# A change to a kernel

A Trainium2 kernel in Tile. Each change is traced through the code before it is run; then its result is given, and at the end why.

## The inputs

From the reference program:

~~~python
D_MODEL = 1024
BATCH = 1
SEQ = 512
DEPTH = 2
N_A_LAYERS = DEPTH // 2
N_B_LAYERS = DEPTH - N_A_LAYERS
EPS = 1e-6
PLE_DIM = 256
D_FF = ((8 * D_MODEL // 3 + 255) // 256) * 256
A_KEY_DIM = 128
A_HEADS = D_MODEL // A_KEY_DIM
A_VAL_DIM = D_MODEL // A_HEADS
A_WIDTH = A_HEADS * A_KEY_DIM
A_CHUNK = 64
B_HEADS = 16
B_NOPE = 128
B_ROPE = 64
B_VDIM = 128
B_Q_LORA = 512
B_KV_LORA = 256
Q_BLOCK = 128
ROPE_THETA = 10000.0
kernel_name = 'yoco_hgrn2_mla_macaron_ple'
_drawn_inputs = setup_inputs
def setup_inputs(seed: int = 0) -> dict:
    key = jax.random.key(seed)
    ks = jax.random.split(key, 24)
    f32 = jnp.float32
    def w(k, shape, fan_in):
        return jax.random.normal(k, shape, f32) * (fan_in ** -0.5)
    def gain(k, shape):
        return 1.0 + 0.02 * jax.random.normal(k, shape, f32)
    offset = jax.random.randint(ks[2], (BATCH, 1), 0, 1024, dtype=jnp.int32)
    positions = offset + jnp.arange(SEQ, dtype=jnp.int32)[None, :]
    return {
        'x': jax.random.normal(ks[0], (BATCH, SEQ, D_MODEL), f32),
        'p': jax.random.normal(ks[1], (DEPTH, BATCH, SEQ, PLE_DIM), f32),
        'positions': positions,
        'norm_gains': gain(ks[3], (DEPTH, 4, D_MODEL)),
        'ffn_w_in': w(ks[4], (DEPTH, 2, D_MODEL, 2 * D_FF), D_MODEL),
        'ffn_w_out': w(ks[5], (DEPTH, 2, D_FF, D_MODEL), D_FF),
        'ple_w_gate': w(ks[6], (DEPTH, D_MODEL, D_MODEL), D_MODEL),
        'ple_w_in': w(ks[7], (DEPTH, PLE_DIM, D_MODEL), PLE_DIM),
        'a_w_in': w(ks[8], (N_A_LAYERS, D_MODEL, 4 * A_WIDTH), D_MODEL),
        'a_lb_logits': 0.1 * jax.random.normal(ks[9], (N_A_LAYERS + 1, A_WIDTH), f32),
        'a_out_gain': gain(ks[10], (N_A_LAYERS, A_VAL_DIM)),
        'a_w_out': w(ks[11], (N_A_LAYERS, A_WIDTH, D_MODEL), A_WIDTH),
        'kv_norm_in': gain(ks[12], (D_MODEL,)),
        'kv_w_down': w(ks[13], (D_MODEL, B_KV_LORA + B_ROPE), D_MODEL),
        'kv_latent_norm': gain(ks[14], (B_KV_LORA,)),
        'kv_w_up': w(ks[15], (B_KV_LORA, B_HEADS * (B_NOPE + B_VDIM)), B_KV_LORA),
        'b_w_dq': w(ks[16], (N_B_LAYERS, D_MODEL, B_Q_LORA), D_MODEL),
        'b_q_norm': gain(ks[17], (N_B_LAYERS, B_Q_LORA)),
        'b_w_uq': w(ks[18], (N_B_LAYERS, B_Q_LORA, B_HEADS * (B_NOPE + B_ROPE)), B_Q_LORA),
        'b_w_out': w(ks[19], (N_B_LAYERS, B_HEADS * B_VDIM, D_MODEL), B_HEADS * B_VDIM),
        'final_norm': gain(ks[20], (D_MODEL,)),
    }
def setup_inputs(seed=0):
    import zlib
    import numpy as np
    out = dict(_drawn_inputs(seed))
    spreads = {}
    factors = {'a_out_gain': 5.632,
     'kv_norm_in': 8.0,
     'kv_latent_norm': 8.0,
     'b_q_norm': 8.0,
     'final_norm': 2.949}
    for name, (base, spread) in spreads.items():
        noise = np.random.default_rng([zlib.crc32(name.encode()), seed]).standard_normal(out[name].shape)
        drawn = base * np.exp(spread * noise) if base else spread * noise
        out[name] = __import__('jax').numpy.asarray(drawn.astype(out[name].dtype))
    for name, factor in factors.items():
        out[name] = (out[name] * factor).astype(out[name].dtype)
    return out
~~~

## The kernel

This version passes the check below. Parts that the changes do not touch are left out, as marked.

~~~python
from contextlib import ExitStack
import numpy as np
import concourse.bass as bass
import concourse.tile as tile
from concourse import mybir
from concourse._compat import with_exitstack
F32 = mybir.dt.float32
F32R = mybir.dt.float32r
I32 = mybir.dt.int32
AF = mybir.ActivationFunctionType
ALU = mybir.AluOpType
AX = mybir.AxisListType
P = 128
T = 512
NT = T // P
D = 1024
KC = D // P
DFF = 2816
NF = DFF // P
NH = NF // 2
A_HEADS = 8
B_HEADS = 16
EPS = 1e-6
WB = 8
STEPS = [1, 4, 16]
MASKED = -(2.0 ** 100)
MAGIC = 12582912.0
TWO_PI_1 = 6.28125
TWO_PI_2 = float(np.float32(2.0 * np.pi - 6.28125).view(np.uint32).__and__(np.uint32(0xFFFFF000)).view(np.float32))
TWO_PI_3 = float(np.float32(2.0 * np.pi - 6.28125 - TWO_PI_2))
PI_LOW = float(np.nextafter(np.float32(np.pi), np.float32(0)))
V_GAIN = 0
V_KVIN = 64
V_FIN = 72
V_LAT = 80
V_QN = 82
V_AOUT = 86
V_LB = 87
V_N = 103
C_ID = 0
C_J = 128
C_MASK = 256
C_FREQ = 768
C_SIGN = 769
C_N = 770
@with_exitstack
def kernel_body(
    ctx: ExitStack,
    tc: tile.TileContext,
    xT: bass.AP,
    pT: bass.AP,
    pos: bass.AP,
    wall: bass.AP,
    vec: bass.AP,
    cst: bass.AP,
    msk: bass.AP,
    outT: bass.AP,
):
    nc = tc.nc
    act, dve, pool, pe = nc.scalar, nc.vector, nc.gpsimd, nc.tensor
    cpool = ctx.enter_context(tc.tile_pool(name="cpool", bufs=1))
    wpool = ctx.enter_context(tc.tile_pool(name="wpool", bufs=1))
    spool = ctx.enter_context(tc.tile_pool(name="spool", bufs=1))
    tpool = ctx.enter_context(tc.tile_pool(name="tpool", bufs=1))
    qpool = ctx.enter_context(tc.tile_pool(name="qpool", bufs=1))
    psum = ctx.enter_context(tc.tile_pool(name="psum", bufs=1, space=bass.MemoryType.PSUM))
    count = [0]
    def name(s):
        count[0] += 1
        return f"{s}{count[0]}"
    def slot(s="s", dt=F32, tag="s"):
        return spool.tile([P, T], dt, tag=tag, bufs=BUFS[tag], name=name(s))
    def tiny(n=4):
        return tpool.tile([P, n], F32, tag="t", bufs=40, name=name("t"))
    def mm_bank():
        return psum.tile([P, T], F32, tag="mm", bufs=4, name=name("mm"))
    def aux_bank():
        return psum.tile([P, T], F32, tag="aux", bufs=4, name=name("aux"))
    BUFS = {"s": 38, "v": 9, "r": 14, "o": 8, "p": 6, "b": 4}
    FETCH_OFF = 200
    EV_OFF = 400
    vc = cpool.tile([P, V_N], F32, name="vc")
    cs = cpool.tile([P, C_N], F32, name="cs")
    ident = cs[:, C_ID : C_ID + P]
    mhalf = cpool.tile([P, NT], F32, name="mhalf")
    dve.memset(mhalf, -0.5)
    ones = cpool.tile([P, 1], F32, name="ones")
    dve.memset(ones, 1.0)
    jmat = cs[:, C_J : C_J + P]
    stream = {"n": 0, "tiles": 0, "ready": [], "now": None}
    def soon(n):
        return tc.high_priority(offset=n)
    def fetch(pieces=1):
        i = stream["tiles"]
        stream["tiles"] += 1
        raw = wpool.tile([P, WB * P], F32, tag="raw", bufs=3, name=name("raw"))
        nc.sync.dma_start(raw, wall[i])
        hi = wpool.tile([P, WB * P], F32R, tag="whi", bufs=3, name=name("whi"))
        lo = wpool.tile([P, WB * P], F32R, tag="wlo", bufs=3, name=name("wlo"))
        n = WB * P // pieces
        for p in range(pieces):
            s = slice(p * n, (p + 1) * n)
            act.copy(hi[:, s], raw[:, s])
            dve.tensor_tensor(out=lo[:, s], in0=raw[:, s], in1=hi[:, s].bitcast(F32), op=ALU.subtract)
        stream["ready"].append((hi, lo))
    def block(n=1):
        j = stream["n"] % WB
        if j == 0:
            if not stream["ready"]:
                with soon(FETCH_OFF if stream["tiles"] > 8 else 0):
                    fetch()
            stream["now"] = stream["ready"].pop(0)
        assert j + n <= WB
        stream["n"] += n
        s = slice(j * P, (j + n) * P)
        return tuple(w[:, s] for w in stream["now"])
    def mm3(out, a, b, first, last):
        pe.matmul(out, a[0], b[0], start=first, stop=False)
        pe.matmul(out, a[0], b[1], start=False, stop=False)
        pe.matmul(out, a[1], b[0], start=False, stop=last)
    def chain(rhs):
        ps = mm_bank()
        n = len(rhs)
        for k in range(n):
            mm3(ps, block(), rhs[k], k == 0, k == n - 1)
        return ps
    def split(src, scale=None, tag="s"):
        hi, lo = slot("hi", F32R, tag), slot("lo", F32R, tag)
        if scale is None:
            act.copy(hi, src)
            dve.tensor_tensor(out=lo, in0=src, in1=hi.bitcast(F32), op=ALU.subtract)
        else:
            act.activation(hi, src, AF.Copy, scale=scale)
            dve.scalar_tensor_tensor(
                out=lo, in0=src, scalar=scale, in1=hi.bitcast(F32), op0=ALU.mult, op1=ALU.subtract
            )
        return hi, lo
    class Stats:
        def __init__(self, n):
            self.n, self.acc, self.seen = n, None, 0
        def add(self, src):
            self.seen += 1
            sq = slot("sq", F32, "r")
            act.activation(sq, src, AF.Square)
            if self.acc is None:
                self.acc = sq
            else:
                eng = dve if self.seen == self.n else pool
                eng.tensor_tensor(out=self.acc, in0=self.acc, in1=sq, op=ALU.add)
        def sums(self):
            return column_sums(self.acc)
        def columns(self, sums=None):
            v, r = tiny(), tiny()
            dve.tensor_scalar(
                out=v, in0=self.sums() if sums is None else sums, scalar1=1.0 / (self.n * P), scalar2=EPS, op0=ALU.mult, op1=ALU.add
            )
            pool.tensor_tensor(out=r, in0=v, in1=mhalf, op=ALU.pow)
            return r
    def column_dots(*srcs):
        pt = aux_bank()
        for j in range(NT):
            for i, src in enumerate(srcs):
                pe.matmul(
                    pt[:, j : j + 1], src[:, j * P : (j + 1) * P], ones[:, 0:1],
                    start=i == 0, stop=i == len(srcs) - 1,
                )
        return pt[:, 0:NT]
    def column_sums(src):
        pt = aux_bank()
        for j in range(NT):
            pe.transpose(pt[:, j * P : (j + 1) * P], src[:, j * P : (j + 1) * P], ident)
        r = tiny()
        dve.tensor_reduce(out=r, in_=pt.rearrange("p (j q) -> p j q", j=NT), axis=AX.X, op=ALU.add)
        return r
    def spread(r):
        pb = aux_bank()
        for j in range(NT):
            pe.transpose(pb[:, j * P : (j + 1) * P], r[:, j : j + 1].to_broadcast([P, P]), ident)
        return pb
    def rows(stats, sums=None):
        r = stats.columns(sums)
        pb = spread(r)
        rb = slot("rb", F32, "b")
        act.copy(rb, pb)
        return r, rb
    x = [slot("x") for _ in range(KC)]
    def load(c):
        nc.sync.dma_start(x[c], xT[c * P : (c + 1) * P, :])
    def gain(col, c):
        return vc[:, col + c : col + c + 1]
    def ffn(xg, rb, post, beside=None, primed=()):
        primed = list(primed)
        for half in range(2):
            hidden = []
            for f in range(NH):
                pg, pu = (primed.pop(0) if primed else chain(xg) for _ in range(2))
                g = slot("g", F32, "r")
                dve.tensor_tensor(out=g, in0=pg, in1=rb, op=ALU.mult)
                act.activation(g, g, AF.Silu)
                pool.tensor_tensor(out=g, in0=g, in1=rb, op=ALU.mult)
                dve.tensor_tensor(out=g, in0=pu, in1=g, op=ALU.mult)
                hidden.append(split(g, None, "o" if f < 4 else "v" if f < 8 else "s"))
                if half == 1 and f == 5 and beside is not None:
                    beside()
            for m in range(KC):
                po = chain(hidden)
                dve.scalar_tensor_tensor(
                    out=x[m], in0=po, scalar=0.5, in1=x[m], op0=ALU.mult, op1=ALU.add
                )
                if half == 1:
                    post(m)
    class Next:
        def __init__(self, cols, stats=True):
            self.cols = cols
            self.xg = [[] for _ in cols]
            self.stats = Stats(KC)
        def __call__(self, m):
            for i, col in enumerate(self.cols):
                self.xg[i].append(split(x[m], gain(col, m)))
            self.stats.add(x[m])
    def gcol(layer, i):
        return V_GAIN + (layer * 4 + i) * KC
    def bounds():
        lbt = tpool.tile([P, 6 * A_HEADS], F32, tag="lb", bufs=1, name="lbt")
        lg0 = vc[:, V_LB : V_LB + A_HEADS]
        lg1 = vc[:, V_LB + A_HEADS : V_LB + 2 * A_HEADS]
        part = [lbt[:, i * A_HEADS : (i + 1) * A_HEADS] for i in range(6)]
        dve.tensor_tensor(out=part[0], in0=lg0, in1=lg1, op=ALU.max)
        dve.tensor_tensor(out=part[1], in0=lg0, in1=part[0], op=ALU.subtract)
        dve.tensor_tensor(out=part[2], in0=lg1, in1=part[0], op=ALU.subtract)
        act.activation(lbt[:, 3 * A_HEADS : 5 * A_HEADS], lbt[:, A_HEADS : 3 * A_HEADS], AF.Exp)
        dve.tensor_tensor(out=part[5], in0=part[3], in1=part[4], op=ALU.add)
        dve.reciprocal(part[0], part[5])
        dve.tensor_tensor(out=part[1], in0=part[3], in1=part[0], op=ALU.mult)
        dve.tensor_scalar(out=part[2], in0=part[1], scalar1=-1.0, scalar2=1.0, op0=ALU.mult, op1=ALU.add)
        return part[1], part[2]
    def hgrn(xg, stats, lower, upper, post):
        rt, rb = rows(stats)
        mk = slot("mk", I32)
        nc.scalar.dma_start(mk[:, 0 : 96 * len(STEPS)], msk)
        outs = [None] * A_HEADS
        place = [(0, 0), (1, 0), (2, 0), (1, 384)]
        def values(p):
            w = [block(2) for _ in range(KC)]
            tiles = []
            for i in range(2):
                pv = mm_bank()
                with soon(EV_OFF):
                    hi, lo = slot("vhi", F32R, "v"), slot("vlo", F32R, "v")
                for n in range(2):
                    j = 2 * i + n
                    cols = slice(256 * n, 256 * n + 256)
                    for k in range(KC):
                        xs = tuple(a[:, j * P : (j + 1) * P] for a in xg[k])
                        mm3(pv[:, cols], xs, w[k], k == 0, k == KC - 1)
                    with soon(EV_OFF):
                        act.activation(hi[:, cols], pv[:, cols], AF.Copy, scale=rt[:, j : j + 1])
                        dve.scalar_tensor_tensor(
                            out=lo[:, cols], in0=pv[:, cols], scalar=rt[:, j : j + 1], in1=hi[:, cols].bitcast(F32),
                            op0=ALU.mult, op1=ALU.subtract,
                        )
                tiles.append((hi, lo))
            return [
                [
                    tuple(a[:, 256 * (j % 2) + P * e : 256 * (j % 2) + P * e + P] for a in tiles[j // 2])
                    for j in range(NT)
                ]
                for e in range(2)
            ]
        def keys(h):
            pf = chain(xg)
            pq = chain(xg)
            with soon(EV_OFF):
                f, k, q, run = slot("f"), slot("k"), slot("q"), slot("T")
                dve.tensor_tensor(out=f, in0=pf, in1=rb, op=ALU.mult)
                dve.scalar_tensor_tensor(
                    out=q, in0=pq, scalar=float(P) ** -0.5, in1=rb, op0=ALU.mult, op1=ALU.mult
                )
                act.activation(k, f, AF.Sigmoid, scale=-1.0)
                act.activation(f, f, AF.Sigmoid)
                pool.tensor_scalar(
                    out=f, in0=f, scalar1=upper[:, h : h + 1], scalar2=lower[:, h : h + 1], op0=ALU.mult, op1=ALU.add
                )
                pool.tensor_scalar(out=k, in0=k, scalar1=upper[:, h : h + 1], scalar2=1.0, op0=ALU.mult, op1=ALU.mult)
                decay, at = [], 0
                def room(n, c):
                    nonlocal at
                    at += n
                    return run[:, at - n : at].rearrange("p (b c) -> p b c", c=c)
# ... lines 290 to 307 left out
        def recur(res, f, k, q, decay, v):
# ... lines 309 to 317 left out
            qq = qpool.tile([P, 2 * T], F32, tag="qq", bufs=2, name=name("qq"))
# ... lines 319 to 371 left out
            def double(t, m):
                nb = T // (2 * m)
                qd = q.rearrange("p (b h m) -> p b h m", h=2, m=m)
                kd = k.rearrange("p (b h m) -> p b h m", h=2, m=m)
                dve.tensor_tensor(
                    out=qd[:, :, 1, :], in0=qd[:, :, 1, :], in1=t[:, :, 0:1].to_broadcast([P, nb, m]), op=ALU.mult
                )
                pool.tensor_tensor(
                    out=kd[:, :, 0, :], in0=kd[:, :, 0, :], in1=t[:, :, 1:2].to_broadcast([P, nb, m]), op=ALU.mult
                )
# ... lines 382 to 432 left out
        def gate(h):
            pg = chain(xg)
            with soon(EV_OFF):
                g = slot("g", F32, "s")
                dve.tensor_tensor(out=g, in0=pg, in1=rb, op=ALU.mult)
                act.activation(g, g, AF.Sigmoid)
            return g
        def finish(h, o1, sg):
            dve.scalar_tensor_tensor(
                out=o1, in0=o1, scalar=vc[:, V_AOUT : V_AOUT + 1], in1=sg, op0=ALU.mult, op1=ALU.mult
            )
            outs[h] = split(o1, None, "o")
        def project(half):
            for m in range(KC):
                po = chain(outs[4 * half : 4 * half + 4])
                with soon(EV_OFF):
                    dve.tensor_tensor(out=x[m], in0=po, in1=x[m], op=ALU.add)
                    if half == 1:
                        post(m)
# ... lines 452 to 472 left out
        project(1)
    def embed(layer):
        pp = []
        for c in range(2):
            raw = slot("p", F32, "r")
            nc.scalar.dma_start(raw, pT[layer, c * P : (c + 1) * P, :])
            pp.append(split(raw, None, "p"))
        return pp
    def ple(xg, pp, rb, post, n=KC):
        emb = []
        for m in range(KC):
            ps = chain(pp)
            e = slot("e", F32, "o")
            act.copy(e, ps)
            emb.append(e)
        for m in range(n):
            pg = chain(xg)
            g = slot("g", F32, "s")
            dve.tensor_tensor(out=g, in0=pg, in1=rb, op=ALU.mult)
            act.activation(g, g, AF.Sigmoid)
            dve.tensor_tensor(out=g, in0=g, in1=emb[m], op=ALU.mult)
            dve.tensor_tensor(out=x[m], in0=x[m], in1=g, op=ALU.add)
            post(m)
        return emb
    def last(xg, pp, rb):
        scaled, stats, halves = [], Stats(KC - 1), []
        def post(m):
            stats.add(x[m])
            o = slot("xf")
            act.activation(o, x[m], AF.Copy, scale=gain(V_FIN, m))
            scaled.append(o)
        m = KC - 1
        emb = ple(xg, pp, rb, post, m)
        w = [block() for _ in range(KC)]
        half = T // 2
        for h in range(2):
            s = slice(h * half, (h + 1) * half)
            pg = mm_bank()
            for k in range(KC):
                mm3(pg[:, 0:half], w[k], tuple(a[:, s] for a in xg[k]), k == 0, k == KC - 1)
            g = slot("g", F32, "v")[:, 0:half]
            dve.tensor_tensor(out=g, in0=pg[:, 0:half], in1=rb[:, s], op=ALU.mult)
            act.activation(g, g, AF.Sigmoid)
            dve.tensor_tensor(out=g, in0=g, in1=emb[m][:, s], op=ALU.mult)
            dve.tensor_tensor(out=g, in0=x[m][:, s], in1=g, op=ALU.add)
            sq = slot("sq", F32, "r")[:, 0:half]
            act.activation(sq, g, AF.Square)
            sums = aux_bank()
            js = range(h * NT // 2, (h + 1) * NT // 2)
            for j in js:
                c = slice(j * P, (j + 1) * P)
                pe.matmul(sums[:, j : j + 1], stats.acc[:, c], ones, start=True, stop=False)
                pe.matmul(sums[:, j : j + 1], sq[:, c.start - s.start : c.stop - s.start], ones, start=False, stop=True)
            v, q = tiny(2), tiny(2)
            act.activation(v, sums[:, js[0] : js[-1] + 1], AF.Copy, scale=1.0 / D, bias=EPS)
            pool.tensor_tensor(out=q, in0=v, in1=mhalf[:, 0:2], op=ALU.pow)
            r = aux_bank()[:, 0:half]
            for n in range(2):
                pe.transpose(r[:, n * P : (n + 1) * P], q[:, n : n + 1].to_broadcast([P, P]), ident)
            halves.append((s, g, r))
        for s, g, r in halves:
            view = outT[:, s].rearrange("(i c p) t -> i p c t", c=2, p=P)
            for i in range(KC // 2):
                o = slot("o").rearrange("p (c t) -> p c t", c=2)
                for c in range(2):
                    n = 2 * i + c
                    if n == m:
                        dve.scalar_tensor_tensor(
                            out=o[:, c], in0=g, scalar=gain(V_FIN, m), in1=r, op0=ALU.mult, op1=ALU.mult
                        )
                    else:
                        dve.tensor_tensor(out=o[:, c], in0=scaled[n][:, s], in1=r, op=ALU.mult)
                nc.sync.dma_start(view[i], o)
    def rotary():
        pi_ = slot("pos", I32, "r")
        nc.scalar.dma_start(pi_, pos.to_broadcast([P, T]))
        pf = slot("posf", F32, "r")
        dve.tensor_copy(pf, pi_)
        ang = slot("ang", F32, "r")
        dve.tensor_scalar(
            out=ang, in0=pf, scalar1=cs[:, C_FREQ : C_FREQ + 1], scalar2=None, op0=ALU.mult
        )
        def nearest(src, unit):
            t, k = slot("t", F32, "r"), slot("k", F32, "r")
            dve.tensor_scalar(out=t, in0=src, scalar1=1.0 / unit, scalar2=MAGIC, op0=ALU.mult, op1=ALU.add)
            dve.tensor_scalar(out=k, in0=t, scalar1=-MAGIC, scalar2=unit, op0=ALU.add, op1=ALU.mult)
            return k
        kt = slot("kt", F32, "r")
        dve.tensor_scalar(out=kt, in0=ang, scalar1=1.0 / (2.0 * np.pi), scalar2=None, op0=ALU.mult)
        kn = nearest(kt, 1.0)
        kh = nearest(kn, 2048.0)
        kl = slot("kl", F32, "r")
        dve.tensor_tensor(out=kl, in0=kn, in1=kh, op=ALU.subtract)
        r = ang
        for c in (TWO_PI_1, TWO_PI_2, TWO_PI_3):
            for kk in (kh, kl):
                new = slot("r", F32, "r")
                dve.scalar_tensor_tensor(out=new, in0=kk, scalar=-c, in1=r, op0=ALU.mult, op1=ALU.add)
                r = new
        rc = slot("rc", F32, "r")
        dve.tensor_scalar(out=rc, in0=r, scalar1=PI_LOW, scalar2=-PI_LOW, op0=ALU.min, op1=ALU.max)
        ra, rq = slot("ra", F32, "r"), slot("rq", F32, "r")
        dve.scalar_tensor_tensor(out=ra, in0=rc, scalar=-1.0, in1=rc, op0=ALU.mult, op1=ALU.max)
        dve.tensor_scalar(
            out=rq, in0=ra, scalar1=-1.0, scalar2=float(np.float32(np.pi / 2)), op0=ALU.mult, op1=ALU.add
        )
        sin, cos = slot("sin", F32, "p"), slot("cos", F32, "p")
        act.activation(sin, rc, AF.Sin)
        act.activation(cos, rq, AF.Sin)
        return sin, cos
    class Shared:
        def __init__(self):
            self.banks = [aux_bank() for _ in range(3)]
            self.xk = {}
        def take(self, c):
            self.xk[c] = split(x[c], gain(V_KVIN, c))
        def add(self, c):
            xk = self.xk.pop(c)
            for m in range(3):
                mm3(self.banks[m], block(), xk, c == 0, c == KC - 1)
        def finish(self, rb):
            self.st = Stats(2)
            self.lat = []
            for m in range(2):
                c = slot("c")
                dve.tensor_tensor(out=c, in0=self.banks[m], in1=rb, op=ALU.mult)
                self.st.add(c)
                self.lat.append(c)
            self.kr = slot("kr")
            dve.tensor_tensor(out=self.kr, in0=self.banks[2], in1=rb, op=ALU.mult)
    def shared(sh, sin, cos):
        st, lat, kr = sh.st, sh.lat, sh.kr
        tab = slot("tab")
        pool.tensor_scalar(out=tab[0:64, :], in0=cos[0:64, :], scalar1=1.0, scalar2=1.0, op0=ALU.mult, op1=ALU.mult)
        pool.tensor_scalar(
            out=tab[64:128, :], in0=sin[64:128, :], scalar1=cs[64:128, C_SIGN : C_SIGN + 1], scalar2=1.0,
            op0=ALU.mult, op1=ALU.mult,
        )
        kt = slot("kt")
        dve.tensor_tensor(out=kt, in0=kr, in1=tab, op=ALU.mult)
        pj = aux_bank()
        pe.matmul(pj, jmat, kt, start=True, stop=True)
        krope = split(pj)
        _, rc = rows(st)
        cn = []
        for m in range(2):
            c = slot("cn")
            dve.scalar_tensor_tensor(
                out=c, in0=lat[m], scalar=gain(V_LAT, m), in1=rc, op0=ALU.mult, op1=ALU.mult
            )
            cn.append(split(c))
        return cn, krope
    def mla(xg, stats, cn, krope, sin, cos, post):
        _, rb = rows(stats)
        st = Stats(4)
        cq = []
        for m in range(4):
            ps = chain(xg)
            c = slot("cq")
            dve.tensor_tensor(out=c, in0=ps, in1=rb, op=ALU.mult)
            st.add(c)
            cq.append(split(c, gain(V_QN, m)))
        rq = st.columns()
        sc = tiny()
        dve.tensor_scalar(out=sc, in0=rq, scalar1=float(192.0 ** -0.5), scalar2=None, op0=ALU.mult)
        def rope(group):
            pa, pb = chain(cq), chain(cq)
            qa, qb, ta, tb = (slot("rt", F32, "p") for _ in range(4))
            act.copy(qa, pa)
            act.copy(qb, pb)
            dve.tensor_tensor(out=ta, in0=qa, in1=cos, op=ALU.mult)
            pool.tensor_tensor(out=tb, in0=qb, in1=sin, op=ALU.mult)
            dve.tensor_tensor(out=ta, in0=ta, in1=tb, op=ALU.subtract)
            h1, l1 = split(ta, None, "b")
            dve.tensor_tensor(out=qb, in0=qb, in1=cos, op=ALU.mult)
            pool.tensor_tensor(out=qa, in0=qa, in1=sin, op=ALU.mult)
            dve.tensor_tensor(out=qb, in0=qb, in1=qa, op=ALU.add)
            h2, l2 = split(qb, None, "b")
            res = []
            for j in range(4):
                d = slot("qr", F32R)
                s = slice(32 * j, 32 * j + 32)
                for i, src in enumerate((h1, h2, l1, l2)):
                    nc.sync.dma_start(d[32 * i : 32 * i + 32, :].bitcast(F32), src[s, :].bitcast(F32))
                res.append(d)
            return res
        def values(p):
            w = [block(2) for _ in range(2)]
            tiles = []
            for i in range(2):
                pv = mm_bank()
                for n in range(2):
                    j = 2 * i + n
                    for k in range(2):
                        ck = tuple(a[:, j * P : (j + 1) * P] for a in cn[k])
                        mm3(pv[:, 256 * n : 256 * n + 256], ck, w[k], k == 0, k == 1)
                tiles.append(split(pv, None, "v"))
            return [
                [
                    tuple(a[:, 256 * (j % 2) + P * e : 256 * (j % 2) + P * e + P] for a in tiles[j // 2])
                    for j in range(NT)
                ]
                for e in range(2)
            ]
        def scores(qr):
            pk = chain(cn)
            kk = split(pk)
            pq = chain(cq)
            qq = split(pq)
            pt = [slot("P", F32, "r") for _ in range(3)]
            where = [(1, 384), (2, 0), (1, 0), (0, 0)]
            den = tiny()
            res = []
            for i in range(NT):
                w = (i + 1) * P
                qs = slice(i * P, w)
                ps = aux_bank()
                s = ps[:, 0:w]
                mm3(s, (qq[0][:, qs], qq[1][:, qs]), (kk[0][:, 0:w], kk[1][:, 0:w]), True, False)
                pe.matmul(s, qr[:, qs], krope[0][:, 0:w], start=False, stop=False)
                pe.matmul(s, qr[:, qs], krope[1][:, 0:w], start=False, stop=True)
                b, o = where[i]
                p = pt[b][:, o : o + w]
                mx, nb = tiny(1), tiny(1)
                dve.tensor_tensor_reduce(
                    out=p, in0=s, in1=cs[:, C_MASK + T - w : C_MASK + T], scale=1.0, scalar=-3.0e38,
                    op0=ALU.add, op1=ALU.max, accum_out=mx,
                )
                dve.tensor_scalar(
                    out=nb, in0=mx, scalar1=sc[:, i : i + 1], scalar2=-1.0, op0=ALU.mult, op1=ALU.mult
                )
                act.activation(p, p, AF.Exp, bias=nb, scale=sc[:, i : i + 1], accum_out=den[:, i : i + 1])
                rl = tiny(1)
                dve.reciprocal(rl, den[:, i : i + 1])
                pool.tensor_scalar(out=p, in0=p, scalar1=rl, scalar2=1.0, op0=ALU.mult, op1=ALU.mult)
                res.append(p)
            return res
        def weigh(prob, v):
            place = [(0, 0), (1, 0), (2, 0), (1, 384)]
            banks = [aux_bank() for _ in range(3)]
            for i in range(NT):
                for j in range(i + 1):
                    b, o = place[j]
                    o += (i - j) * P
                    pe.transpose(banks[b][:, o : o + P], prob[i][:, j * P : (j + 1) * P], ident)
            at = []
            for b, w in ((0, 512), (1, 512), (2, 256)):
                hi, lo = slot("ph", F32R, "r"), slot("pl", F32R, "r")
                act.copy(hi[:, 0:w], banks[b][:, 0:w])
                dve.tensor_tensor(
                    out=lo[:, 0:w], in0=banks[b][:, 0:w], in1=hi[:, 0:w].bitcast(F32), op=ALU.subtract
# ... lines 724 to 731 left out
        outs = []
        def project(n, part):
            pair = outs[2 * n : 2 * n + 2]
            for m in range(part * KC // 2, (part + 1) * KC // 2):
                po = chain(pair[::-1] if n < B_HEADS // 2 - 1 else pair)
                dve.tensor_tensor(out=x[m], in0=po, in1=x[m], op=ALU.add)
                if n == B_HEADS // 2 - 1:
                    post(m)
        qr, vals = rope(0), values(0)
        last = None
        for h in range(B_HEADS):
            ahead = h < B_HEADS - 1
            rotated, value = qr[h % 4], vals[h % 2]
            if h % 4 == 3 and ahead:
                qr = rope(h // 4 + 1)
            if h % 2 == 1 and ahead:
                vals = values(h // 2 + 1)
            pr = scores(rotated)
            if last is not None:
                outs.append(weigh(*last))
            last = (pr, value)
# ... lines 753 to 755 left out
        outs.append(weigh(*last))
        for part in range(2):
            project(B_HEADS // 2 - 1, part)
    first = Next([gcol(0, 0)])
    primed, heads = [mm_bank() for _ in range(4)], []
    def prime(c, *ks):
        for k in ks:
            w = tuple(a[:, k * P : (k + 1) * P] for a in heads[c])
            mm3(primed[c], w, first.xg[0][k], k == 0, k == KC - 1)
    def head(pieces=1):
        fetch(pieces)
        heads.append(stream["ready"].pop(0))
        stream["n"] += WB
    with tc.manual_schedule(engines={mybir.EngineType.SP, mybir.EngineType.PE}):
        nc.sync.dma_start(vc, vec)
        load(0)
        first(0)
        head(4)
        prime(0, 0)
        for m in range(1, KC):
            load(m)
            first(m)
            if m == 2:
                head(2)
                prime(0, 1, 2)
                prime(1, 0, 1, 2)
            if m == 4:
                head(2)
                for c in range(2):
                    prime(c, 3, 4)
                prime(2, *range(5))
            if m == 5:
                nc.sync.dma_start(cs, cst)
            if m > 4:
                for c in range(3):
                    if m < KC - 1:
                        prime(c, m)
        sums = first.stats.sums()
        for c in range(3):
            prime(c, KC - 1)
        head()
        rb = rows(first.stats, sums)[1]
        prime(3, *range(KC))
    tables, held = [], []
    n1 = Next([gcol(0, 1)])
    def prepare():
        tables.extend(rotary())
        tables.extend(bounds())
    ffn(first.xg[0], rb, n1, prepare, primed)
    sin, cos, lower, upper = tables
    n2 = Next([gcol(0, 2)])
    hgrn(n1.xg[0], n1.stats, lower, upper, n2)
    n3 = Next([gcol(0, 3)])
    ffn(n2.xg[0], rows(n2.stats)[1], n3, lambda: held.append(embed(0)))
    n4 = Next([gcol(1, 0)])
    rb = rows(n3.stats)[1]
    sh = Shared()
    def both(m):
        n4(m)
        sh.take(m)
        if m > 0:
            sh.add(m - 1)
    ple(n3.xg[0], held[0], rb, both)
    sh.add(KC - 1)
    rb = rows(n4.stats)[1]
    sh.finish(rb)
    cn, krope = shared(sh, sin, cos)
    n5 = Next([gcol(1, 1)])
    ffn(n4.xg[0], rb, n5)
    n6 = Next([gcol(1, 2)])
    mla(n5.xg[0], n5.stats, cn, krope, sin, cos, n6)
    n7 = Next([gcol(1, 3)])
    ffn(n6.xg[0], rows(n6.stats)[1], n7, lambda: held.append(embed(1)))
    last(n7.xg[0], held[1], rows(n7.stats)[1])
def _blocks(w):
    k, m = w.shape
    return w.reshape(k // P, P, m // P, P).transpose(2, 0, 1, 3).reshape(-1, P, P)
def _rows(w):
    k, m = w.shape
    return w.reshape(k // P, P, m // P, P).transpose(0, 2, 1, 3).reshape(-1, P, P)
def _stream(i):
    out = []
    def ffn(l, n):
        wi = i["ffn_w_in"][l, n]
        wo = i["ffn_w_out"][l, n]
        for half in range(2):
            for f in range(half * NH, half * NH + NH):
                out.append(_blocks(wi[:, f * P : (f + 1) * P]))
                out.append(_blocks(wi[:, DFF + f * P : DFF + (f + 1) * P]))
            out.append(_blocks(wo[half * NH * P : (half + 1) * NH * P]))
    def ple(l, beside=None):
        out.append(_blocks(i["ple_w_in"][l]))
        for m in range(KC):
            out.append(_blocks(i["ple_w_gate"][l][:, m * P : (m + 1) * P]))
            if beside is not None and m > 0:
                out.append(_blocks(beside[(m - 1) * P : m * P]))
        if beside is not None:
            out.append(_blocks(beside[(KC - 1) * P :]))
    ffn(0, 0)
    wa = i["a_w_in"][0]
    wq, wf, wi, wg = (wa[:, n * D : (n + 1) * D] for n in range(4))
    wo = i["a_w_out"][0]
    def head(w, h, n=1):
        return w[:, h * P : (h + n) * P]
    pairs = A_HEADS // 2
    for p in range(-1, pairs):
        if p < pairs - 1:
            out.append(_rows(head(wi, 2 * p + 2, 2)))
            for h in (2 * p + 2, 2 * p + 3):
                out.append(_blocks(head(wf, h)))
                out.append(_blocks(head(wq, h)))
        if p > 0:
            out.extend(_blocks(head(wg, 2 * p - 2 + e)) for e in range(2))
        if p == pairs - 1:
            out.extend(_blocks(head(wg, 2 * p + e)) for e in range(2))
    out.append(_blocks(wo[: 4 * P]))
    out.append(_blocks(wo[4 * P :]))
    ffn(0, 1)
    wd = i["kv_w_down"]
    x1, x2 = wd[:, 256:288], wd[:, 288:320]
    ple(0, np.concatenate([wd[:, :256], x1, x2, x2, x1], axis=1))
    ffn(1, 0)
    out.append(_blocks(i["b_w_dq"][0]))
    wq = i["b_w_uq"][0].reshape(512, B_HEADS, 192)
    wk = i["kv_w_up"].reshape(256, B_HEADS, 256)
    wo = i["b_w_out"][0]
    def turned(g):
        g = slice(4 * g, 4 * g + 4)
        out.append(_blocks(wq[:, g, 128:160].reshape(512, P)))
        out.append(_blocks(wq[:, g, 160:192].reshape(512, P)))
    def valued(p):
        out.append(_rows(wk[:, 2 * p : 2 * p + 2, 128:].reshape(256, 2 * P)))
    turned(0)
    valued(0)
    def project(n, part):
        a, b, c = 2 * n * P, (2 * n + 1) * P, (2 * n + 2) * P
        rows = [wo[a:b], wo[b:c]]
        if n < B_HEADS // 2 - 1:
            rows = rows[::-1]
        out.append(_blocks(np.concatenate(rows, axis=0)[:, part * D // 2 : (part + 1) * D // 2]))
    for h in range(B_HEADS):
        ahead = h < B_HEADS - 1
        if h % 4 == 3 and ahead:
            turned(h // 4 + 1)
        if h % 2 == 1 and ahead:
            valued(h // 2 + 1)
        out.append(_blocks(wk[:, h, :128]))
        out.append(_blocks(wq[:, h, :128]))
        if h > 2:
            project((h - 1) // 2 - 1, 1 - h % 2)
    project(B_HEADS // 2 - 2, 1)
    for part in range(2):
        project(B_HEADS // 2 - 1, part)
    ffn(1, 1)
    ple(1)
    w = np.concatenate(out, axis=0)
    n = w.shape[0]
    assert n % WB == 0
    return np.ascontiguousarray(w.reshape(n // WB, WB, P, P).transpose(0, 2, 1, 3)).reshape(n // WB, P, WB * P)
def _constants():
    c = np.zeros((P, C_N), np.float32)
# ... lines 917 to 921 left out
    c[:, C_FREQ] = np.tile(freq, 4)
# ... lines 923 to 927 left out
        first = 4 * m * (t // (3 * m)) + m * (t % (3 * m) // m)
        masks.append(((s >= first) & (s < first + m)).astype(np.int32))
    return c, np.concatenate(masks, axis=1)
def _columns(v):
    return np.ascontiguousarray(np.asarray(v).reshape(-1, P).T)
def kernel(**inputs):
# ... lines 934 to 959 left out
    args = [
        nc.dram_tensor(f"in_{k}", a.shape, mybir.dt.from_np(a.dtype), kind="ExternalInput").ap()
        for k, a in arrays.items()
    ]
    args.append(nc.dram_tensor("out_0_dram", (D, T), F32, kind="ExternalOutput").ap())
# ... lines 965 to 969 left out
~~~

## The check

Each version is built for the chip and then run in the instruction-level simulator with its race detector on. The run must end, and the outputs must be finite and agree with the reference within bounds. A version can fail by a data race, a semaphore race, a deadlock, NaN or inf, wrong values, a read of memory that it has not written, or a refusal by the build. The simulator fills memory that was never written with NaN and refuses most reads of bytes that still belong to an earlier tile. Tile gives a tile its slot at its first write; tiles of one tag take their slots in the order in which the code first writes them, while other ready work may be reordered; a deadlock over slots is found when the kernel is built.

## Change 1, to the kernel above

~~~diff
--- before.py
+++ after.py
@@ -17,7 +17,9 @@
 KC = D // P
 DFF = 2816
 NF = DFF // P
-NH = NF // 2
+GROUPS = [(0, 8), (8, 16), (16, 22)]
+PLAIN = 2
+HT = T // 2
 A_HEADS = 8
 B_HEADS = 16
 EPS = 1e-6
@@ -76,7 +78,7 @@
         return psum.tile([P, T], F32, tag="mm", bufs=4, name=name("mm"))
     def aux_bank():
         return psum.tile([P, T], F32, tag="aux", bufs=4, name=name("aux"))
-    BUFS = {"s": 38, "v": 9, "r": 14, "o": 8, "p": 6, "b": 4}
+    BUFS = {"s": 40, "v": 8, "r": 11, "o": 8, "p": 6, "b": 2}
     FETCH_OFF = 200
     EV_OFF = 400
     vc = cpool.tile([P, V_N], F32, name="vc")
@@ -90,11 +92,11 @@
     stream = {"n": 0, "tiles": 0, "ready": [], "now": None}
     def soon(n):
         return tc.high_priority(offset=n)
-    def fetch(pieces=1):
-        i = stream["tiles"]
-        stream["tiles"] += 1
-        raw = wpool.tile([P, WB * P], F32, tag="raw", bufs=3, name=name("raw"))
+    def raw_tile(i):
+        raw = wpool.tile([P, WB * P], F32, tag="raw", bufs=5, name=name("raw"))
         nc.sync.dma_start(raw, wall[i])
+        return raw
+    def halves_of(raw, pieces=1):
         hi = wpool.tile([P, WB * P], F32R, tag="whi", bufs=3, name=name("whi"))
         lo = wpool.tile([P, WB * P], F32R, tag="wlo", bufs=3, name=name("wlo"))
         n = WB * P // pieces
@@ -102,7 +104,11 @@
             s = slice(p * n, (p + 1) * n)
             act.copy(hi[:, s], raw[:, s])
             dve.tensor_tensor(out=lo[:, s], in0=raw[:, s], in1=hi[:, s].bitcast(F32), op=ALU.subtract)
-        stream["ready"].append((hi, lo))
+        return hi, lo
+    def fetch(pieces=1):
+        i = stream["tiles"]
+        stream["tiles"] += 1
+        stream["ready"].append(halves_of(raw_tile(i), pieces))
     def block(n=1):
         j = stream["n"] % WB
         if j == 0:
@@ -188,26 +194,130 @@
         nc.sync.dma_start(x[c], xT[c * P : (c + 1) * P, :])
     def gain(col, c):
         return vc[:, col + c : col + c + 1]
-    def ffn(xg, rb, post, beside=None, primed=()):
+    def mixes(nx):
+        col, xg = nx.cols[0], nx.xg[0]
+        res = []
+        for i in range(KC // 2):
+            be, bo = slot("be", F32, "r"), slot("bo", F32, "r")
+            for b, m in ((be, 2 * i), (bo, 2 * i + 1)):
+                pool.tensor_scalar(out=b, in0=x[m], scalar1=gain(col, m), scalar2=1.0, op0=ALU.mult, op1=ALU.mult)
+            ta, tb = slot("ta", F32, "r"), slot("tb", F32, "r")
+            one, two = slice(0, HT), slice(HT, T)
+            dve.tensor_tensor(out=ta[:, one], in0=be[:, one], in1=be[:, two], op=ALU.subtract)
+            dve.tensor_tensor(out=ta[:, two], in0=bo[:, two], in1=be[:, two], op=ALU.subtract)
+            dve.scalar_tensor_tensor(
+                out=tb[:, one], in0=ta[:, one], scalar=-1.0, in1=bo[:, two], op0=ALU.mult, op1=ALU.subtract
+            )
+            dve.scalar_tensor_tensor(
+                out=tb[:, two], in0=tb[:, one], scalar=-1.0, in1=bo[:, one], op0=ALU.mult, op1=ALU.subtract
+            )
+            sa, sb = split(ta), split(tb)
+            e, o = xg[2 * i], xg[2 * i + 1]
+            res.append([
+                tuple(a[:, t] for a in part)
+                for part, t in ((e, one), (o, one), (o, two), (sb, two), (sa, one), (sb, one), (sa, two))
+            ])
+        return [[r[n] for r in res] for n in range(7)]
+    def product(out, w, b, first):
+        for e in range(2):
+            for i in range(KC // 2):
+                s = slice((4 * e + i) * P, (4 * e + i + 1) * P)
+                o = out[:, e * HT : (e + 1) * HT]
+                for n, (u, v) in enumerate(((0, 0), (0, 1), (1, 0))):
+                    pe.matmul(
+                        o, w[u][:, s], b[i][v], start=first and e + i + n == 0, stop=False, skip_group_check=True
+                    )
+    def pair(b, rb):
+        n = stream["tiles"]
+        stream["tiles"] += 4
+        stream["n"] += 4 * WB
+        assert not stream["ready"] and stream["n"] % WB == 0
+        two = lambda a: a.rearrange("p (f t) -> p f t", f=2)
+        rbt = [rb[:, h * HT : (h + 1) * HT].unsqueeze(1).to_broadcast([P, 2, HT]) for h in range(2)]
+        g = qpool.tile([P, 2 * T], F32, tag="qq", bufs=2, name=name("g"))
+        gt = [g.rearrange("p (f h t) -> p f h t", f=2, h=2)[:, :, h, :] for h in range(2)]
+        def summed(i, j):
+            raw = raw_tile(n + i)
+            nc.gpsimd.dma_start(raw, wall[n + j], accum_op=ALU.add)
+            return raw
+        with soon(FETCH_OFF):
+            ra = raw_tile(n)
+            w = halves_of(ra)
+        bx = aux_bank()
+        product(bx, w, b[0], True)
+        e1 = mm_bank()
+        with soon(EV_OFF):
+            act.copy(e1, bx)
+        with soon(FETCH_OFF):
+            rs = summed(2, 3)
+            w = halves_of(rs)
+        bz = aux_bank()
+        product(bz, w, b[4], True)
+        s5 = slot("s5", F32, "r")
+        with soon(EV_OFF):
+            act.copy(s5, bz)
+        with soon(FETCH_OFF):
+            dve.tensor_tensor(out=ra, in0=rs, in1=ra, op=ALU.add)
+            w = halves_of(ra)
+        product(bx, w, b[5], False)
+        e2 = mm_bank()
+        with soon(EV_OFF):
+            dve.tensor_tensor(out=e2, in0=bx, in1=s5, op=ALU.add)
+        with soon(FETCH_OFF):
+            rc = raw_tile(n + 1)
+            w = halves_of(rc)
+        product(e1, w, b[1], False)
+        with soon(EV_OFF):
+            dve.tensor_tensor(out=gt[0], in0=two(e1), in1=rbt[0], op=ALU.mult)
+        with soon(FETCH_OFF):
+            w = halves_of(summed(0, 2))
+        product(bx, w, b[6], False)
+        e3 = mm_bank()
+        with soon(EV_OFF):
+            act.copy(e3, bx)
+            dve.tensor_tensor(out=s5, in0=bx, in1=s5, op=ALU.add)
+        with soon(FETCH_OFF):
+            dve.tensor_tensor(out=rc, in0=ra, in1=rc, op=ALU.add)
+            w = halves_of(rc)
+        product(e2, w, b[2], False)
+        with soon(EV_OFF):
+            dve.tensor_tensor(out=gt[1], in0=two(e2), in1=rbt[1], op=ALU.mult)
+            act.activation(g, g, AF.Silu)
+        with soon(FETCH_OFF):
+            w = halves_of(raw_tile(n + 3))
+        product(e3, w, b[3], False)
+        with soon(EV_OFF):
+            for h, u in ((1, s5), (0, e3)):
+                dve.scalar_tensor_tensor(out=gt[h], in0=two(u), scalar=-1.0, in1=gt[h], op0=ALU.mult, op1=ALU.mult)
+        return [g[:, f * T : (f + 1) * T] for f in range(2)]
+    def ffn(nx, rb, post, beside=None, primed=()):
         primed = list(primed)
-        for half in range(2):
+        xg, b = nx.xg[0], None
+        for lo, hi in GROUPS:
             hidden = []
-            for f in range(NH):
-                pg, pu = (primed.pop(0) if primed else chain(xg) for _ in range(2))
-                g = slot("g", F32, "r")
-                dve.tensor_tensor(out=g, in0=pg, in1=rb, op=ALU.mult)
-                act.activation(g, g, AF.Silu)
-                pool.tensor_tensor(out=g, in0=g, in1=rb, op=ALU.mult)
-                dve.tensor_tensor(out=g, in0=pu, in1=g, op=ALU.mult)
-                hidden.append(split(g, None, "o" if f < 4 else "v" if f < 8 else "s"))
-                if half == 1 and f == 5 and beside is not None:
-                    beside()
+            def keep(h):
+                hidden.append(split(h, None, "o" if len(hidden) < 4 else "v"))
+            for f in range(lo, hi):
+                if f < PLAIN:
+                    pg, pu = (primed.pop(0) if primed else chain(xg) for _ in range(2))
+                    g = slot("g", F32, "r")
+                    dve.tensor_tensor(out=g, in0=pg, in1=rb, op=ALU.mult)
+                    act.activation(g, g, AF.Silu)
+                    dve.tensor_tensor(out=g, in0=pu, in1=g, op=ALU.mult)
+                    keep(g)
+                    if f == 0:
+                        b = mixes(nx)
+                elif f % 2 == 0:
+                    for h in pair(b, rb):
+                        keep(h)
+                    if f == 18 and beside is not None:
+                        beside()
             for m in range(KC):
                 po = chain(hidden)
-                dve.scalar_tensor_tensor(
-                    out=x[m], in0=po, scalar=0.5, in1=x[m], op0=ALU.mult, op1=ALU.add
-                )
-                if half == 1:
+                t = slot("t", F32, "r")
+                dve.scalar_tensor_tensor(out=t, in0=po, scalar=0.5, in1=rb, op0=ALU.mult, op1=ALU.mult)
+                dve.tensor_tensor(out=x[m], in0=t, in1=x[m], op=ALU.add)
+                if hi == NF:
                     post(m)
     class Next:
         def __init__(self, cols, stats=True):
@@ -643,11 +753,11 @@
             dve.tensor_tensor(out=ta, in0=qa, in1=cos, op=ALU.mult)
             pool.tensor_tensor(out=tb, in0=qb, in1=sin, op=ALU.mult)
             dve.tensor_tensor(out=ta, in0=ta, in1=tb, op=ALU.subtract)
-            h1, l1 = split(ta, None, "b")
+            h1, l1 = split(ta)
             dve.tensor_tensor(out=qb, in0=qb, in1=cos, op=ALU.mult)
             pool.tensor_tensor(out=qa, in0=qa, in1=sin, op=ALU.mult)
             dve.tensor_tensor(out=qb, in0=qb, in1=qa, op=ALU.add)
-            h2, l2 = split(qb, None, "b")
+            h2, l2 = split(qb)
             res = []
             for j in range(4):
                 d = slot("qr", F32R)
@@ -801,12 +911,12 @@
     def prepare():
         tables.extend(rotary())
         tables.extend(bounds())
-    ffn(first.xg[0], rb, n1, prepare, primed)
+    ffn(first, rb, n1, prepare, primed)
     sin, cos, lower, upper = tables
     n2 = Next([gcol(0, 2)])
     hgrn(n1.xg[0], n1.stats, lower, upper, n2)
     n3 = Next([gcol(0, 3)])
-    ffn(n2.xg[0], rows(n2.stats)[1], n3, lambda: held.append(embed(0)))
+    ffn(n2, rows(n2.stats)[1], n3, lambda: held.append(embed(0)))
     n4 = Next([gcol(1, 0)])
     rb = rows(n3.stats)[1]
     sh = Shared()
@@ -821,11 +931,11 @@
     sh.finish(rb)
     cn, krope = shared(sh, sin, cos)
     n5 = Next([gcol(1, 1)])
-    ffn(n4.xg[0], rb, n5)
+    ffn(n4, rb, n5)
     n6 = Next([gcol(1, 2)])
     mla(n5.xg[0], n5.stats, cn, krope, sin, cos, n6)
     n7 = Next([gcol(1, 3)])
-    ffn(n6.xg[0], rows(n6.stats)[1], n7, lambda: held.append(embed(1)))
+    ffn(n6, rows(n6.stats)[1], n7, lambda: held.append(embed(1)))
     last(n7.xg[0], held[1], rows(n7.stats)[1])
 def _blocks(w):
     k, m = w.shape
@@ -838,11 +948,14 @@
     def ffn(l, n):
         wi = i["ffn_w_in"][l, n]
         wo = i["ffn_w_out"][l, n]
-        for half in range(2):
-            for f in range(half * NH, half * NH + NH):
-                out.append(_blocks(wi[:, f * P : (f + 1) * P]))
-                out.append(_blocks(wi[:, DFF + f * P : DFF + (f + 1) * P]))
-            out.append(_blocks(wo[half * NH * P : (half + 1) * NH * P]))
+        sides = [_blocks(wi[:, c : c + DFF]).reshape(NF, KC, P, P) for c in (0, DFF)]
+        for lo, hi in GROUPS:
+            for f in range(lo, hi):
+                if f < PLAIN:
+                    out.extend(side[f] for side in sides)
+                elif f % 2 == 0:
+                    out.extend(side[f + e, odd::2] for side in sides for odd in range(2) for e in range(2))
+            out.append(_blocks(wo[lo * P : hi * P]))
     def ple(l, beside=None):
         out.append(_blocks(i["ple_w_in"][l]))
         for m in range(KC):
~~~

### Trace

1. The diff, hunk by hunk.
 - `NH` becomes `GROUPS = [(0, 8), (8, 16), (16, 22)]`, `PLAIN = 2` and `HT = 256`.
 - `BUFS` changes: "s" 38 to 40, "v" 9 to 8, "r" 14 to 11, "b" 4 to 2.
 - `fetch` is divided into `raw_tile` (tag "raw", `bufs` 3 to 5) and `halves_of` (tags "whi", "wlo").
 - `mixes` is new: four temporaries in "r" per pair of chunks, and `split(ta), split(tb)` in the default tag.
 - `product` and `pair` are new: seven half-width products on two aux banks and three mm banks, `g` in tag "qq", accumulating DMAs on gpsimd.
 - `ffn` takes `nx`, keeps hidden tiles in "o" and "v", and moves the second `rb` factor after the output product.
 - `rope` moves its two splits from "b" to "s".
 - The callers and the `_stream` order follow.

2. SBUF space. Tag "raw" grows by two tiles of 1024 fp32, which is 8192 bytes per partition. The `BUFS` sum goes from 38+9+14+8+6+4 = 79 to 40+8+11+8+6+2 = 75, four tiles of 2048 bytes less, again 8192 bytes. `g` has the shape, tag and `bufs=2` of the existing "qq" tile. The total is unchanged.

3. Weight order. For f = 2 the stream gives `side[f + e, odd::2] for side in sides for odd in range(2) for e in range(2)`: tile n holds the even-k gate blocks of f and f+1, n+1 the odd gate, n+2 the even up, n+3 the odd up. Each has 2 × 4 = 8 blocks, one `WB` tile, and `product` indexes `4 * e + i`. `pair` advances `tiles` by 4 and `n` by 32. Two plain f values use 4 tiles of 8 blocks, so `stream["n"] % WB == 0` holds at the first pair. The output blocks take 64, 64 and 48 blocks, all multiples of 8. The indices agree.

4. PSUM bits. Could `product(e1, w, b[1], False)` overwrite the copied value? A ScalarE write does not set the written bits, as the Trainium skill's "PSUM — Partial Sum Buffer" states, so the bits must come from earlier matmuls. The four plain chains in each `ffn` are full-width users of tag "mm", which has four banks, and they come before the first pair. Both halves of e1, e2 and e3 are written without `start`, so the bits stay set. The half-width `start` of hgrn's `pv` does clear bits on a bank, but full-width chains of `project` and the plain f values follow. In `product`, only e = i = n = 0 has `start`, and the second half finds clear bits and overwrites. This part stands, given that the chains cycle through the banks.

5. Operands. `dve.tensor_tensor(out=e2, in0=bx, in1=s5, ...)` has one PSUM input and fp32 output. The gpsimd work in `mixes` is on SBUF. `nc.gpsimd.dma_start(..., accum_op=ALU.add)` is on SWDGE, the engine the skill's "DMA: Bandwidth & Descriptors" requires for accumulation; Tile orders it behind the sync DMA into the same tile. The keyword itself is not seen elsewhere in the printed code.

6. Tag "raw". In one pair the tiles are ra, rs, rc, the sum of tiles 0 and 2, and the last: five first writes in that order, at most five live. ra's last read is `in0=ra, in1=rc`. No circle there.

7. Tags "v", "o", "b". A group of 8 puts four splits in "o" (8 tiles) and four in "v" (8 tiles), which fits. In mla, `values(1)` at h = 1 makes 4 + 4 = 8 "v" tiles, and at h = 3 the first pair's have been read by `weigh`. For "b", the `rb` of n4 and the `rc` of `shared` are two live tiles; mla's comes after both have ended. Lines of hgrn are left out, so its "v" use beyond `values` stays unjudged.

8. Tag "s", first ffn. `x` holds 8 for the whole kernel. `first.xg[0]` holds 8 splits × 2 = 16. `mixes` makes `sa, sb = split(ta), split(tb)` for i = 0..3: 4 × 4 = 16. The sum is 40, exactly `BUFS["s"]`. The mixed operands and the `xg` slices are last read in the pair of f = 20; the next `split(x[m], ...)` comes in the last group's `post`, after that. `rotary` uses "r" and "p", and `bounds` uses tpool. The same 40 holds in the second ffn. Both fit without a spare.

9. Tag "s", third ffn, `ffn(n4, rb, n5)`. What else lives there? Before it, `cn, krope = shared(sh, sin, cos)` runs. In `shared`, `krope = split(pj)` uses the default tag "s": 2 tiles. `cn.append(split(c))` runs for m = 0 and 1, also tag "s": 4 tiles. Their readers are in `mla`: `mm3(..., ck, w[k], ...)` in `values`, `chain(cn)` and the `krope` matmuls in `scores`, all after this ffn. So 6 tiles are held through the whole ffn.

10. Count at `b = mixes(nx)` there: 8 (`x`) + 16 (`n4.xg[0]`) + 6 = 30, leaving 10 of 40 even with `lat`, `kr`, `tab`, `kt` and the unsplit `c` tiles all released. `mixes` asks for 16. The splits for i = 0 and 1 take 8, `sa` of i = 2 takes 2, and the high half of `sb` for i = 2 finds no slot. At i = 3 four more would be needed.

11. Can anything release a slot? The `xg` tiles are read by b[0], b[1] and b[2] in every pair up to f = 20. Inside the first pair, `product(bz, w, b[4], True)` loops over i = 0..3 and reads `sa` of i = 3, whose first write follows that of the blocked `sb`. So no pair can finish, and no `xg` tile is released. `x` lives to the end. `cn` and `krope` wait for mla, which needs n5, which needs this ffn's `post`. The f = 1 chains read `xg` but do not end its life. The circle is closed.

12. Earlier accounting in the passing code: 30 plus the three hidden splits of f = 8..10 in "s" (6 tiles) made 36 of 38. That hidden load has moved away, but 16 mixed tiles replaced it, and the two added slots do not cover the difference of six.

13. Remaining places. The sign scheme (`ra` becomes rs + ra, final `scalar=-1.0`) treats the up half as negated, consistently across the two final products. `po * 0.5 * rb` replaces the earlier per-hidden factor, and is valid because `rb` varies along tokens only. `rope` in "s" comes after the ffn's tiles have ended. Parts of _constants, kernel, keys, mla, recur and weigh are left out; none decides step 11.

14. Weighing. The slot circle in "s" during the third ffn holds on every schedule, since 46 live tiles are required against 40, and it is met when the kernel is built. A build refusal over the accumulating DMA is only a possibility. The forecast is a deadlock over slots.

Verdict before the run: it deadlocks (chance of passing: 4 in 100).

### Result

The version deadlocked.

~~~text
DeadlockException: Deadlock detected!
Tile whi1757_10900 (needed by I-10902, InstTensorCopy from kernel.py::105) is waiting for a slot of tag 'whi' of pool 'wpool' (bufs=3); all of that tag's slots are held by whi1743_10772, whi1747_10804, whi1754_10868.
Tile raw1783_11100 (needed by I-11101, InstDMACopy from kernel.py::97) is waiting for a slot of tag 'raw' of pool 'wpool' (bufs=5); all of that tag's slots are held by raw1750_10834, raw1759_10930, raw1767_10971, raw1772_11004, raw1780_11069.
Tile hi1715_10643 (needed by I-10645, InstTensorCopy from kernel.py::136) is waiting for a slot of tag 's' of pool 'spool' (bufs=40); all of that tag's slots are held by hi1570_10024, hi1580_10070, hi1593_10132, hi1603_10188, hi1616_10250, hi1626_10306, hi1636_10362, hi1649_10424, hi1668_10489, hi1677_10513, hi1680_10519, hi1697_10603, hi1699_10607, hi1705_10621, hi1707_10625, hi1713_10639, lo1571_10025, lo1581_10071, lo1594_10133, lo1604_10189, lo1617_10251, lo1627_10307, lo1637_10363, lo1650_10425, lo1669_10490, lo1678_10514, lo1681_10520, lo1698_10604, lo1700_10608, lo1706_10622, lo1708_106 [cut]
If the tiles on a line above must be live at the same time, raise bufs= for their tag or give some of them another tag.
  line 1078, in kernel: with tile.TileContext(nc, schedule_with_timeline_sim=True) as tc:
~~~

## Trying a fix

Steps 9 to 11 found it: `hi1715_10643` is the high half of `sb` at i = 2, refused by tag 's' (bufs=40, holder list cut). A repair must take six tiles off "s"; unsplit `cn` and `krope` fit "p", whose six slots then hold only `sin` and `cos`.

~~~diff
--- before.py
+++ after.py
@@ -723,13 +723,14 @@
         pj = aux_bank()
         pe.matmul(pj, jmat, kt, start=True, stop=True)
-        krope = split(pj)
+        krope = slot("krope", F32, "p")
+        act.copy(krope, pj)
         _, rc = rows(st)
         cn = []
         for m in range(2):
-            c = slot("cn")
+            c = slot("cn", F32, "p")
             dve.scalar_tensor_tensor(
                 out=c, in0=lat[m], scalar=gain(V_LAT, m), in1=rc, op0=ALU.mult, op1=ALU.mult
             )
-            cn.append(split(c))
+            cn.append(c)
         return cn, krope
     def mla(xg, stats, cn, krope, sin, cos, post):
@@ -933,4 +934,6 @@
     n5 = Next([gcol(1, 1)])
     ffn(n4, rb, n5)
+    krope = split(krope)
+    cn = [split(c) for c in cn]
     n6 = Next([gcol(1, 2)])
     mla(n5.xg[0], n5.stats, cn, krope, sin, cos, n6)
~~~

In the third ffn "s" holds 8 + 16 + 16 = 40, with no spare, as in the first two. Tag "p" holds `sin`, `cos` and three kept tiles, five of six, and the late splits free three before `rope` needs four. Values and the space total stay as they were. The risk is what the deadlock hid: mla with "r" at 11, the copies into PSUM before matmuls without `start`, and the accumulating DMA. These look sound but were never run. Chance of passing: 73 in 100.

The patched version passed the check.

The run confirms that the version with `krope` and `cn` kept unsplit in "p" builds and agrees with the reference in the simulator; it was not run on a chip. The patch cures the fault for the check. It gives up early splits: the three splits now come after the third ffn, in its tag "s". That ffn holds 40 of 40 slots, so one more long-lived tile of "s" there would deadlock again. Taking six tiles off "s" is not the only repair, as "must" above has it: six more slots in "s" would also meet the count, but no run here shows whether the space allows them.

## Why change 1 failed

The rule is the check's: a tile takes its slot at its first write, and tiles of one tag are first written in code order. A tag must therefore hold every tile that has to be live at once, whatever the schedule.

Before the change, no `mixes` drew on "s", and the third ffn peaked at 36 of 38.

On a chip. The build stops while the instructions are being ordered, so no program exists and nothing reaches a chip.

The trace in hindsight. The forecast was right, by the real cause, and steps 9 to 11 decided it.

Step 12 is false in "do not cover the difference of six": replacing 6 hidden tiles by 16 mixed ones is a growth of 10, from 36 to 46. The two old spare slots and the two added ones cover 4, and 6 is the shortfall.

Step 4 rested on a guess about how the chains cycle through the banks, and step 7 left hgrn's "v" use open. The patched version keeps those lines and passed, as it keeps the `accum_op` that step 5 doubted and the signs of step 13.

To carry over. When a helper shared by several calls gains tiles of a common tag, count the live tiles at each call site, including results made before the call and read only after it, as `krope` and `cn` are here.
